# A change to a kernel

A Trainium2 kernel in raw Bass. Each change is traced through the code before it is run; then its result is given, and at the end why.

## The inputs

From the reference program:

~~~python
D_MODEL = 1024
BATCH = 1
SEQ = 512
DEPTH = 2
GRID_W = 64
CTX_LEN = 256
EPS = 1e-6
CONV_CH = 512
CONV_WIDTH = 31
N_HEADS = 8
QK_NOPE = 64
QK_ROPE = 32
V_HEAD = 64
Q_LORA = 256
KV_LORA = 128
ROPE_BASE = 10000.0
Q_BLOCK = 128
SC_CH = D_MODEL
SC_WIDTH = 3
N_EXPERTS = 64
TOP_K = 6
N_GROUPS = 8
TOPK_GROUPS = 4
D_EXPERT = 256
D_SHARED = 256
ROUTED_SCALE = 2.5
ROUTE_BLOCK = 128
N_EVEN = (DEPTH + 1) // 2
N_ODD = DEPTH // 2
IN_A = 2 * CONV_CH
IN_EVEN = IN_A + Q_LORA + KV_LORA + QK_ROPE
OUT_EVEN = CONV_CH + N_HEADS * V_HEAD
kernel_name = "hybrid_convmla_shortconv_moe_dit"
_drawn_inputs = setup_inputs
def setup_inputs(seed: int = 0) -> dict:
    key = jax.random.key(seed)
    ks = iter(jax.random.split(key, 40))
    def nrm(shape, scale):
        return jax.random.normal(next(ks), shape, jnp.float32) * scale
    def gain(shape):
        return 1.0 + nrm(shape, 0.05)
    D = D_MODEL
    return {
        "x": nrm((BATCH, SEQ, D), 1.0),
        "c": nrm((BATCH, D), 1.0),
        "ctx": nrm((BATCH, CTX_LEN, D), 1.0),
        "c_ctx": nrm((D,), 1.0),
        "ada_w": nrm((DEPTH, D, 6 * D), 0.5 * D ** -0.5),
        "ada_b": nrm((DEPTH, 6 * D), 0.02),
        "norm_mix_w": gain((DEPTH, D)),
        "norm_ffn_w": gain((DEPTH, D)),
        "ev_w_in": nrm((N_EVEN, D, IN_EVEN), D ** -0.5),
        "ev_conv_w": nrm((N_EVEN, CONV_WIDTH, 1, CONV_CH), CONV_WIDTH ** -0.5),
        "ev_conv_b": nrm((N_EVEN, CONV_CH), 0.02),
        "ev_ln_w": gain((N_EVEN, CONV_CH)),
        "ev_ln_b": nrm((N_EVEN, CONV_CH), 0.02),
        "ev_q_norm_w": gain((N_EVEN, Q_LORA)),
        "ev_kv_norm_w": gain((N_EVEN, KV_LORA)),
        "ev_w_uq": nrm((N_EVEN, Q_LORA, N_HEADS, QK_NOPE + QK_ROPE), Q_LORA ** -0.5),
        "ev_w_ukv": nrm((N_EVEN, KV_LORA, N_HEADS, QK_NOPE + V_HEAD), KV_LORA ** -0.5),
        "ev_w_out": nrm((N_EVEN, OUT_EVEN, D), OUT_EVEN ** -0.5),
        "od_w_in": nrm((N_ODD, D, 3 * SC_CH), D ** -0.5),
        "od_conv_w": nrm((N_ODD, SC_WIDTH, 1, SC_CH), SC_WIDTH ** -0.5),
        "od_w_out": nrm((N_ODD, SC_CH, D), SC_CH ** -0.5),
        "router_w": nrm((DEPTH, D, N_EXPERTS), D ** -0.5),
        "router_bias": nrm((DEPTH, N_EXPERTS), 0.01),
        "exp_w_gate": nrm((DEPTH, N_EXPERTS, D, D_EXPERT), D ** -0.5),
        "exp_w_up": nrm((DEPTH, N_EXPERTS, D, D_EXPERT), D ** -0.5),
        "exp_w_down": nrm((DEPTH, N_EXPERTS, D_EXPERT, D), D_EXPERT ** -0.5),
        "sh_w_gate": nrm((DEPTH, D, D_SHARED), D ** -0.5),
        "sh_w_up": nrm((DEPTH, D, D_SHARED), D ** -0.5),
        "sh_w_down": nrm((DEPTH, D_SHARED, D), D_SHARED ** -0.5),
        "final_norm_w": gain((D,)),
    }
def setup_inputs(seed=0):
    import zlib
    import numpy as np
    out = dict(_drawn_inputs(seed))
    spreads = {}
    factors = {'ev_q_norm_w': 2.899}
    for name, (base, spread) in spreads.items():
        noise = np.random.default_rng([zlib.crc32(name.encode()), seed]).standard_normal(out[name].shape)
        drawn = base * np.exp(spread * noise) if base else spread * noise
        out[name] = __import__('jax').numpy.asarray(drawn.astype(out[name].dtype))
    for name, factor in factors.items():
        out[name] = (out[name] * factor).astype(out[name].dtype)
    return out
~~~

## The kernel

This version passes the check below. Parts that the changes do not touch are left out, as marked.

~~~python
import concourse.bass as bass
from concourse import mybir
from contextlib import ExitStack
import numpy as np
P = 128
D = 1024
N = 512
NCTX = 256
KEYS = NCTX + N
KC = D // P
TT, TC = N // P, NCTX // P
CONV, TAPS = 512, 31
PAD = TAPS // 2
CC = CONV // P
HEADS, NOPE, ROPE, VH = 8, 64, 32, 64
QL, KVL = 256, 128
LAT = QL + KVL + ROPE
EXPERTS, TOPK, GROUPS, TOPG = 64, 6, 8, 4
# ... lines 19 to 29 left out
HB = 512
DEPTH = 2
UNIT = KC // 2 * 2 * DE
# ... lines 33 to 39 stand in the diff
        sem = lambda name: stack.enter_context(nc.semaphore(name))
        both = lambda name: [sem(f"{name}_{b}") for b in range(2)]
        layers = lambda name: [sem(f"{name}_l{l}") for l in range(DEPTH)]
        keep = lambda name, shape, dt=f32: stack.enter_context(nc.sbuf_tensor(name, shape, dt))
        h = keep("h", [P, TT, D])
        ident = keep("ident", [P, P])
        ones = keep("ones", [P, P])
        before = keep("before", [P, P])
        iota_row = keep("iota_row", [P, P])
# ... lines 49 to 58 stand in the diff
        b2b = keep("b2b", [P, D])
        def region():
            return ExitStack()
        rr = region()
        mr = lambda name, shape, dt=f32: rr.enter_context(nc.sbuf_tensor(name, shape, dt))
        score = mr("score", [P, TT, EXPERTS])
        sel = mr("sel", [P, TT, EXPERTS])
# ... lines 66 to 74 left out
        rbias = mr("rbias", [P, EXPERTS])
        nblk = mr("nblk", [P, EXPERTS])
        pend = mr("pend", [P, EXPERTS])
        bst = mr("bst", [P, EXPERTS])
        code = mr("code", [P, TT * TOPK])
        codei = mr("codei", [P, 2, TT * TOPK], i32)
        slotf = mr("slotf", [P, TT * TOPK])
# ... lines 82 to 90 stand in the diff
        rstd = keep("rstd", [P, 24])
        rope = keep("rope", [P, N])
# ... lines 93 to 97 left out
        m0 = lambda name, shape, dt=f32: r0.enter_context(nc.sbuf_tensor(name, shape, dt))
# ... lines 99 to 130 left out
        m0b = lambda name, shape, dt=f32: r0b.enter_context(nc.sbuf_tensor(name, shape, dt))
# ... lines 132 to 148 stand in the diff
        mm = lambda name, shape, dt=f32: rm.enter_context(nc.sbuf_tensor(name, shape, dt))
# ... lines 150 to 153 left out
        mr = lambda name, shape, dt=f32: rr.enter_context(nc.sbuf_tensor(name, shape, dt))
# ... lines 155 to 188 left out
        yl = ry.enter_context(nc.sbuf_tensor("yl", [P, 2, TOPK, D], f32))
# ... lines 190 to 192 left out
        pp = [stack.enter_context(nc.psum_tensor(f"pp{i}", [P, 2 * HB], f32)) for i in range(4)]
        bank = lambda i: pp[i // 2][:, (i % 2) * HB:(i % 2 + 1) * HB]
# ... lines 195 to 201 stand in the diff
        cw_ps = sem("cw_ps"); cw_out = sem("cw_out")
        wlat_in = sem("wlat_in"); wlat_swap = sem("wlat_swap"); wab_in = both("wab_in"); wab_used = sem("wab_used")
        wu_in = sem("wu_in"); wu_swap = sem("wu_swap"); wo_in = sem("wo_in")
        lat_ps = sem("lat_ps"); lat_out = sem("lat_out"); lat_sq = sem("lat_sq"); lat_var = sem("lat_var"); lat_std = sem("lat_std")
        lat_n = sem("lat_n"); latT_ps = sem("latT_ps"); latT_out = sem("latT_out")
# ... lines 207 to 212 left out
        q_ps = sem("q_ps"); qn_out = sem("qn_out"); qr_out = sem("qr_out")
        s_ps = sem("s_ps"); mx = sem("mx"); ex = sem("ex"); pt_ps = sem("pt_ps"); pt_out = sem("pt_out"); pv_ps = sem("pv_ps")
        o_out = sem("o_out"); oT_ps = sem("oT_ps"); oT_out = sem("oT_out")
        y_ps = sem("y_ps"); y_g = sem("y_g"); h_new = sem("h_new")
# ... lines 217 to 223 stand in the diff
        for name in ("w_in0 w_in1 w_in2 w_in3 w_in4 w_in5 x_in0 x_in1 yw0 yw1 ye0 ye1 yp0 yp1 xp0 x_used x_hi x_lo x_id y_id "
                     "gu_h gu s hm hp h_hi ho whg whd w_gu w_d fence").split():
            L[name] = [sem(name)] * DEPTH
        fin_o = sem("fin_o"); stored = sem("stored"); fw_in = sem("fw_in")
# ... lines 228 to 254 left out
        after = lambda b, i: (1, i) if b == 0 else (0, i + 1)
        prior = lambda b, i: (1, i - 1) if b == 0 else (0, i)
        Y3 = [y.rearrange("(t p e) d -> p t e d", p=P, e=8) for y in Y_dram]
        F3 = [f.rearrange("(t p) d -> p t d", p=P) for f in F_dram]
        adaw_d = [a["ada_w"][l].rearrange("(p k) n -> p k n", k=KC) for l in range(DEPTH)]
# ... lines 260 to 289 stand in the diff
                    sp.wait_ge(wab_used, ci - 1)
                for j in range(2):
                    sp.dma_start(wab[:, ci % 2, :, j, :], win_d[:, :, j * CONV + ci * P:j * CONV + (ci + 1) * P]).then_inc(wab_in[ci % 2], 16)
# ... lines 293 to 318 stand in the diff
                                 src.rearrange("(p k) n -> p k n", k=KC)[:, u * KC // 2:(u + 1) * KC // 2, :]).then_inc(s[f"w_in{r}"], 16)
# ... lines 320 to 363 left out
                for t in range(TT):
                    if t >= 2:
# ... lines 366 to 372 stand in the diff
            sp.dma_start(b2b[:, :], a["final_norm_w"].rearrange("(a n) -> a n", a=1).partition_broadcast(P).rearrange("p a d -> p (a d)")).then_inc(fw_in, 16)
# ... lines 374 to 377 left out
        @block.gpsimd
# ... lines 379 to 396 stand in the diff
                for half in range(2):
# ... lines 398 to 408 left out
            pool.wait_ge(krc_out, 1)
            pool.wait_ge(wu_swap, 4)
            pool.wait_ge(pool_set, 6)
            for b in range(2):
# ... lines 413 to 421 stand in the diff
                last = pool.value_load(last_loop_pair[0:1, 2 * l:2 * l + 1], min_val=10, max_val=MAXP - 2) + 1
# ... lines 423 to 432 left out
                def gather(b, i, behind):
# ... lines 434 to 437 left out
                    def rows(n):
# ... lines 439 to 462 left out
                    gather(b, 0, False)
# ... lines 464 to 469 stand in the diff
            mmul = nc.tensor.matmul
            def split_mm(o, lh, ll, rh, rl, start, stop):
# ... lines 472 to 504 stand in the diff
            for ci in range(SCC):
# ... lines 506 to 512 stand in the diff
                    if n == 0:
                        pe.wait_ge(rn_done, TT + TC)
                    if n >= 2:
                        pe.wait_ge(t_out, n - 1)
# ... lines 517 to 535 left out
            for ci in range(CC):
# ... lines 537 to 539 left out
                for j in range(2):
# ... lines 541 to 546 stand in the diff
                    ins = nc.tensor.transpose(bank(j)[:, t * P:(t + 1) * P], cqs[:, t, j:QL:2], ident[:, :])
# ... lines 548 to 552 left out
            for t in range(TT):
                ins = nc.tensor.transpose(bank(3)[:, t * P:(t + 1) * P], cqs[:, t, QL:], ident[:, :])
# ... lines 555 to 562 stand in the diff
                mmul(bank(4 + t % 2), ckvT[:, t * P:(t + 1) * P], wukv[:, :, NOPE:], start=True, stop=True).then_inc(v_ps, 1)
# ... lines 564 to 568 left out
            for hd in range(HEADS):
                if hd >= 1:
                    pe.wait_ge(pt_out, TT * hd)
# ... lines 572 to 577 stand in the diff
                pe.wait_ge(kn_out, hd + 1)
                pe.wait_ge(qn_out, hd + 1)
                pe.wait_ge(qr_out, hd + 1)
# ... lines 581 to 588 left out
                for t in range(TT):
# ... lines 590 to 601 stand in the diff
                    for j in range(KEYS // P):
# ... lines 603 to 620 left out
            def mix_out(l, left, n_chunks, wv, base):
                for n in range(2 * TT):
                    t, half = n // 2, n % 2
# ... lines 624 to 633 left out
            def experts(l):
# ... lines 635 to 684 left out
                for q in range(TT):
                    ins = mmul(bank(0)[:, 0:EXPERTS], ones[:, :], mask[:, q, :], start=(q == 0), stop=(q == TT - 1))
# ... lines 687 to 693 stand in the diff
                for n in range(TT * TOPK):
                    pe.wait_ge(s["hot"], at(l, "hot", 2 * (n + 1)))
                    mmul(bank(0)[:, 0:COLS], hot_s[:, n % 4, :], hot_b[:, n % 4, :], start=(n == 0), stop=(n == TT * TOPK - 1)).then_inc(s["hot_used"], 1)
# ... lines 697 to 717 left out
                run_blocks(pe, last, step)
# ... lines 719 to 725 stand in the diff
                if k >= 2:
                    pe.wait_ge(t_out, 2 * KC + k - 1)
# ... lines 728 to 741 left out
            wo1v = wo1.rearrange("p b k n -> p (b k n)").rearrange("p (c n) -> p c n", n=D)
# ... lines 743 to 745 left out
        def _(act):
            act.wait_ge(c_in, 32)
            nc.scalar.activation(csil[:, :, :], ccol[:, :, :], ACT.Silu).then_inc(csil_ok, 1)
# ... lines 749 to 775 stand in the diff
                w = QL + KVL if t < TT else KVL
                nc.scalar.activation(cqs[:, t, QL + KVL - w:], bank(2 + t % 2)[:, 0:w], ACT.Copy).then_inc(lat_out, 1)
# ... lines 778 to 787 left out
            for ci in range(CC):
                act.wait_ge(wab_used, ci + 1)
# ... lines 790 to 796 stand in the diff
            act.wait_ge(latT_ps, 4)
            nc.scalar.activation(ckvT[:, 0:NCTX], bank(2)[:, 0:NCTX], ACT.Copy, scale=kvw[:, 0:1]).then_inc(latT_out, 1)
            nc.scalar.activation(ckvT[:, NCTX:], bank(3), ACT.Copy, scale=kvw[:, 0:1]).then_inc(latT_out, 1)
# ... lines 800 to 802 left out
            for hd in range(HEADS):
# ... lines 804 to 807 left out
                for t in range(TT):
# ... lines 809 to 812 left out
                    nc.scalar.activation(pe_[:, n % 2, :], pp[n % 2][:, 0:KEYS], ACT.Exp, bias=stat[:, n % 4, 0:1],
                                         accum_out=stat[:, n % 4, 1:2]).then_inc(ex, 1)
# ... lines 815 to 828 left out
            for ci in range(CC):
                act.wait_ge(dn, ci + 1)
                nc.scalar.activation(catT[:, 0, ci, :], cy[:, ci, :], ACT.Silu, scale=cvw[:, ci, TAPS + 1:TAPS + 2],
                                     bias=cvw[:, ci, TAPS + 2:TAPS + 3]).then_inc(ca_out, 1)
            def experts(l):
# ... lines 834 to 840 stand in the diff
                nc.scalar.activation(rwh[:, :, :], rw[:, :, :], ACT.Copy).then_inc(s["rw_hi"], 1)
# ... lines 842 to 904 left out
            for t in range(TT):
                act.wait_ge(L["hfin"][0], TT)
# ... lines 907 to 913 stand in the diff
                if ci >= 2:
                    act.wait_ge(z_out, ci - 1)
                nc.scalar.activation(cgs[:, ci % 2, :], bank(2 + 3 * (ci % 2) + 1), ACT.Copy).then_inc(cg_out, 1)
# ... lines 917 to 923 left out
        def _(dve):
# ... lines 925 to 928 left out
            def link(ins):
# ... lines 930 to 958 stand in the diff
                V.tensor_scalar(rn[:, t, :], h[:, t, :] if t < TT else hc[:, t - TT, :], rstd[:, t:t + 1], None, ALU.mult).then_inc(rn_done, 1)
# ... lines 960 to 966 stand in the diff
            link(V.tensor_scalar(rstd[:, k0:k0 + TT + TC], ssq[:, k0:k0 + TT + TC], 1.0 / KVL, EPS, ALU.mult, ALU.add))
            V.reciprocal(rstd[:, q0:k0 + TT + TC], rstd[:, q0:k0 + TT + TC]).then_inc(lat_var, 1)
# ... lines 969 to 977 left out
            V.tensor_tensor(krT[R0:R1, NCTX:], rt[R0:R1, 0, :], rt[R0:R1, 1, :], ALU.add).then_inc(kr_out, 1)
            dve.wait_ge(pool_set, 6)
# ... lines 980 to 985 stand in the diff
                    link(V.tensor_scalar(cy[:, ci, :], vpad[:, ci, 0:N], cvw[:, ci, 0:1], cvw[:, ci, TAPS:TAPS + 1], ALU.mult, ALU.add))
# ... lines 987 to 995 left out
            for hd in range(HEADS):
# ... lines 997 to 1005 left out
                for t in range(TT):
# ... lines 1007 to 1009 left out
                    for _ in range(4):
# ... lines 1011 to 1016 stand in the diff
                pass
# ... lines 1018 to 1025 left out
            dve.wait_ge(cstd, 1)
            dve.wait_ge(d_done, CC)
# ... lines 1028 to 1034 stand in the diff
                    V.tensor_tensor(tmp[:, n % 2, :], bank(base + n % 2), g1b[:, cols], ALU.mult).then_inc(y_g, 1)
                    dve.wait_ge(y_g, 2 * TT * l + n + 1)
                    V.tensor_tensor(h[:, t, cols], h[:, t, cols], tmp[:, n % 2, :], ALU.add).then_inc(h_new, 1)
            residual(0, rt, 4)
            def bc(ap, shape):
# ... lines 1040 to 1048 stand in the diff
                    V.tensor_tensor(acc[:, t, :], acc[:, t, :], b2b[:, :], ALU.add).then_inc(s["f_done"], 1)
                dve.wait_ge(s["rw_hi"], at(l, "rw_hi", 1))
# ... lines 1051 to 1120 left out
                link(V.tensor_tensor_scan(pend[:, :], ones[:, 0:EXPERTS], nblk[:, :], 0.0, ALU.mult, ALU.add))
                link(V.tensor_scalar(junk_e[:, :], pend[:, :], iota_part[:, 0:1], None, ALU.is_le, ALU.add, accum_out=becol[:, :]))
# ... lines 1123 to 1130 stand in the diff
                link(V.tensor_reduce(code[:, :].rearrange("p (t k) -> p t k", k=TOPK), eqw[:, :, :, :], AX.X, ALU.add))
# ... lines 1132 to 1152 left out
                    V.tensor_scalar(hot_s[:, n % 4, :], iota_row[:, :], slotf[:, n:n + 1], None, ALU.is_equal).then_inc(s["hot"], 1)
                    V.tensor_scalar(hot_b[:, n % 4, :], iota_row[:, 0:COLS], blkf[:, n:n + 1], pair_val[:, t, k:k + 1], ALU.is_equal, ALU.mult).then_inc(s["hot"], 1)
                dve.wait_ge(s["be_ps"], at(l, "be_ps", 1))
                V.tensor_scalar(etab[:, :], bank(1)[0:1, 256:256 + COLS], float(EXPERTS - 1), None, ALU.min).then_inc(s["tables"], 1)
                link(V.tensor_scalar(last_loop_pair[:, 2 * l + 1:2 * l + 2], pend[0:1, EXPERTS - 1:EXPERTS], -3.0, None, ALU.add))
                V.tensor_scalar(last_loop_pair[:, 2 * l:2 * l + 1], last_loop_pair[:, 2 * l + 1:2 * l + 2], 1, None, ALU.logical_shift_right).then_inc(s["tables"], 1)
                dve.wait_ge(s["hot_used"], at(l, "hot_used", TT * TOPK))
                V.tensor_scalar(vtab[:, :], bank(0)[:, 0:COLS], float(EMPTY), None, ALU.add).then_inc(s["tables"], 1)
                dve.wait_ge(s["tables"], at(l, "tables", 3))
                V.tensor_scalar(ttab[:, :], vtab[:, :], 3, None, ALU.logical_shift_right).then_inc(s["tables"], 1)
# ... lines 1163 to 1166 left out
                def rows_lo(b, i):
                    for g in range(2):
                        dve.wait_ge(s["x_hi"], 2 * cn.n(b, i) + g + 1)
                        part = slice(g * KC // 2, (g + 1) * KC // 2)
# ... lines 1171 to 1198 left out
                for t in range(TT):
                    dve.wait_ge(s[f"yl_in{t % 2}"], at(l, f"yl_in{t % 2}", 16 * (t // 2 + 1)))
# ... lines 1201 to 1206 stand in the diff
            stats(0, TT, D, 3 * TT + TC, var_done)
# ... lines 1208 to 1214 stand in the diff
                dve.wait_ge(cg_out, ci + 1)
                dve.wait_ge(u3_ps, 3 * ci + 2)
                V.tensor_tensor(zz[:, b, 1:N + 1], bank(2 + 3 * b + 2), cgs[:, b, :], ALU.mult).then_inc(z_out, 1)
# ... lines 1218 to 1234 left out
def constants():
    half = ROPE // 2
# ... lines 1237 to 1240 left out
    cos, sin = np.cos(ang), np.sin(ang)
# ... lines 1242 to 1251 stand in the diff
    nc = bacc.Bacc("TRN2", target_bir_lowering=False, num_devices=1)
    arrays = {name: np.ascontiguousarray(inputs[name]) for name in NAMES}
# ... lines 1254 to 1261 stand in the diff
~~~

## The check

Each version is built for the chip and then run in the instruction-level simulator with its race detector on. The run must end, and the outputs must be finite and agree with the reference within bounds. A version can fail by a data race, a semaphore race, a deadlock, NaN or inf, wrong values, a read of memory that it has not written, or a refusal by the build. The simulator fills memory that was never written with NaN and refuses most reads of bytes that still belong to an earlier tile.

## Change 1, to the kernel above

~~~diff
--- before.py
+++ after.py
@@ -33,7 +33,7 @@
 def build(nc, a, out, scratch):
     f32, f32r, i32, u32 = mybir.dt.float32, mybir.dt.float32r, mybir.dt.int32, mybir.dt.uint32
     ALU, ACT, AX = mybir.AluOpType, mybir.ActivationFunctionType, mybir.AxisListType
-    F_dram, Y_dram = scratch
+    F_dram, Y_dram, M_dram = scratch
     x, c, ctx_in, c_ctx = a["x"], a["c"], a["ctx"], a["c_ctx"]
     stack = ExitStack()
     with stack:
@@ -49,10 +49,10 @@
         iota_part = keep("iota_part", [P, 1])
         pair_val = keep("pair_val", [P, TT, 8])
         one_over = keep("one_over", [P, P])
-        first_row = keep("first_row", [2, P])
         ccol = keep("ccol", [P, 2, KC])
         csil = keep("csil", [P, 2, KC])
-        acol = keep("acol", [P, 2, KC, 2])
+        acol = keep("acol", [P, 2, 2, KC])
+        nwcol = keep("nwcol", [P, DEPTH, KC])
         g1b = keep("g1b", [P, D])
         g2b = keep("g2b", [P, D])
         a2b = keep("a2b", [P, D])
@@ -82,9 +82,10 @@
         blkf = mr("blkf", [P, TT * TOPK])
         junk_e = mr("junk_e", [P, EXPERTS])
         rr.close()
-        nrow = keep("nrow", [2, D])
-        mrow = keep("mrow", [2, 2, D])
-        adab = keep("adab", [P, 2, HB])
+        nrow = keep("nrow", [P, D])
+        mrow = keep("mrow", [2, 2, HB])
+        adab = keep("adab", [2, 2, HB])
+        rt = keep("rt", [P, 2, HB])
         adaw = keep("adaw", [P, 2, KC, HB])
         last_loop_pair = keep("last_loop_pair", [1, 2 * DEPTH], i32)
         ssq = keep("ssq", [P, 24])
@@ -132,17 +133,17 @@
         catT = m0b("catT", [P, 2, CC, N])
         oo = m0b("oo", [P, TT, HEADS * VH])
         r0b.close()
-        rt = adab
         wo0 = adaw
         r1 = region()
         m1 = lambda name, shape, dt=f32: r1.enter_context(nc.sbuf_tensor(name, shape, dt))
         rn1 = m1("rn1", [P, TT, D])
         aT1 = m1("aT1", [P, KC, N])
-        w3 = m1("w3", [P, 3, KC, 3, P])
         zz = m1("zz", [P, 2, N + 2])
         cgs = m1("cgs", [P, 2, N])
         zt = m1("zt", [P, 2, N])
         oT1 = m1("oT1", [P, SCC, N])
+        gap1 = m1("gap1", [P, D - 4])
+        w3 = m1("w3", [P, 3, KC, 3, P])
         r1.close()
         wo1 = adaw
         rm = region()
@@ -195,7 +196,7 @@
         c_in = sem("c_in"); x_in = sem("x_in"); hc_in = sem("hc_in"); const_in = sem("const_in"); rows_in = sem("rows_in")
         q_const = sem("q_const"); pool_set = sem("pool_set")
         ada_in = both("ada_in"); ada_ps = sem("ada_ps"); ada_row = sem("ada_row")
-        ada_gain = sem("ada_gain"); ada_out_ps = sem("ada_out_ps"); ada_col = sem("ada_col"); ada_out = sem("ada_out"); nrow_in = sem("nrow_in")
+        mod_st = both("mod_st"); acol_in = sem("acol_in"); ada_col = sem("ada_col"); g1_in = sem("g1_in"); ab_in = sem("ab_in"); g2_in = sem("g2_in")
         csil_ok = sem("csil_ok")
         sq_done = sem("sq_done"); var_done = sem("var_done"); std_done = sem("std_done"); rn_done = sem("rn_done")
         t_ps = sem("t_ps"); t_out = sem("t_out")
@@ -217,7 +218,7 @@
         w3_in = [sem(f"w3_in{i}") for i in range(3)]
         u3_ps = sem("u3_ps"); cg_out = sem("cg_out"); z_out = sem("z_out"); o1_out = sem("o1_out")
         PER = {"f_done": TT, "f_stored": 16 * TT, "fT_ps": KC, "fT_out": KC, "lg_ps": 1, "sc_out": 1, "rt": 1,
-               "rk_in": 1, "rk_ps": 1, "hot": 2 * TT * TOPK, "hot_used": TT * TOPK, "tables": 4, "be_ps": 1, "rconst_in": 32,
+               "rk_in": 1, "rk_ps": 1, "places": 1, "hot": 2 * TT * TOPK, "hot_used": TT * TOPK, "tables": 4, "be_ps": 1, "rconst_in": 32,
                "rw_hi": 1, "rw_lo": 1, "fT_hi": KC, "comb": TT * TOPK, "hfin": TT, "yl_in0": 16 * TT // 2, "yl_in1": 16 * TT // 2}
         L = {name: [sem(name)] * DEPTH for name in PER}
         at = lambda l, name, n: PER[name] * l + n
@@ -260,30 +261,24 @@
         win_d = a["ev_w_in"][0].rearrange("(p k) n -> p k n", k=KC)
         w3_d = a["od_w_in"][0].rearrange("(p k) (j n) -> p k j n", k=KC, j=3)
         NSEC = 6
-        LAST_ROW = (1, 4)
+        SH1, SC1, G1, SH2, SC2, G2 = range(NSEC)
+        CHUNKS = 2 * NSEC
+        FIRST = 4
+        MID = 4
         @block.sync
         def _(sp):
             sp.dma_start(ccol[:, 0, :], c.rearrange("a (p k) -> (a p) k", k=KC)).then_inc(c_in, 16)
             sp.dma_start(ccol[:, 1, :], c_ctx.rearrange("(p k) -> p k", k=KC)).then_inc(c_in, 16)
             sp.dma_start(h[:, :, :], x[0].rearrange("(t p) d -> p t d", p=P)).then_inc(x_in, 16)
             sp.dma_start(hc[:, :, :], ctx_in[0].rearrange("(t p) d -> p t d", p=P)).then_inc(hc_in, 16)
-            def load_ada(l):
-                def load_norm(name, which):
-                    if which + 2 * l:
-                        sp.wait_ge(ada_gain, which + 2 * l)
-                    sp.dma_start(nrow[:, :], a[name][l:l + 1, :].partition_broadcast(2).rearrange("p a d -> p (a d)")).then_inc(nrow_in, 16)
-                load_norm("norm_mix_w", 0)
-                for n in range(2 * NSEC):
-                    m = 2 * NSEC * l + n
-                    if m >= 2:
-                        sp.wait_ge(ada_row, m - 1)
-                    if n == 8:
-                        load_norm("norm_ffn_w", 1)
-                    if l and n == 0:
-                        sp.wait_ge(h_new, 2 * TT)
-                    sp.dma_start(adaw[:, m % 2, :, :], adaw_d[l][:, :, n * HB:(n + 1) * HB]).then_inc(ada_in[m % 2], 16)
-                    sp.dma_start(adab[0:2, m % 2, :], a["ada_b"][l:l + 1, n * HB:(n + 1) * HB].partition_broadcast(2).rearrange("p a d -> p (a d)")).then_inc(ada_in[m % 2], 16)
-            load_ada(0)
+            def load_ada(m):
+                l, n = m // CHUNKS, m % CHUNKS
+                if m >= 2:
+                    sp.wait_ge(ada_row, m - 1)
+                sp.dma_start(adaw[:, m % 2, :, :], adaw_d[l][:, :, n * HB:(n + 1) * HB]).then_inc(ada_in[m % 2], 16)
+                sp.dma_start(adab[:, m % 2, :], a["ada_b"][l:l + 1, n * HB:(n + 1) * HB].partition_broadcast(2).rearrange("p a d -> p (a d)")).then_inc(ada_in[m % 2], 16)
+            for m in range(FIRST):
+                load_ada(m)
             sp.dma_start(wlat[:, :, 0:LAT], win_d[:, :, 2 * CONV:]).then_inc(wlat_in, 16)
             for ci in range(CC):
                 if ci >= 2:
@@ -293,26 +288,32 @@
                 if ci == 1:
                     sp.dma_start(wuq[:, :, :, 0:NOPE + ROPE], a["ev_w_uq"][0].rearrange("(p j) h d -> p j h d", j=2)).then_inc(wu_in, 16)
                     sp.dma_start(wukv[:, :, :], a["ev_w_ukv"][0]).then_inc(wu_in, 16)
-            sp.wait_ge(ada_row, 2 * NSEC)
+                    load_ada(FIRST)
+                    load_ada(FIRST + 1)
+            for m in range(FIRST + 2, DEPTH * CHUNKS):
+                load_ada(m)
             wo0v = wo0.rearrange("p b k n -> p (b k n)").rearrange("p (c n) -> p c n", n=D)
+            sp.wait_ge(ada_row, DEPTH * CHUNKS - 1)
             sp.dma_start(wo0v[:, 0:CC, :], a["ev_w_out"][0, 0:CONV, :].rearrange("(c p) n -> p c n", p=P)).then_inc(wo_in, 16)
+            sp.wait_ge(ada_row, DEPTH * CHUNKS)
             sp.dma_start(wo0v[:, CC:2 * CC, :], a["ev_w_out"][0, CONV:, :].rearrange("(p c) n -> p c n", c=CC)).then_inc(wo_in, 16)
+            def load_wo():
+                wo1v = wo1.rearrange("p b k n -> p (b k n)").rearrange("p (c n) -> p c n", n=D)
+                sp.dma_start(wo1v, a["od_w_out"][0].rearrange("(c p) n -> p c n", p=P)).then_inc(wo_in, 16)
             def load_short_conv():
                 for ci in range(SCC):
-                    if ci < 3:
-                        if ci == 0:
-                            sp.wait_ge(L["hfin"][0], TT)
-                    else:
+                    if ci == 3:
+                        load_wo()
+                    if ci >= 3:
                         sp.wait_ge(u3_ps, 3 * (ci - 2))
                     for j in range(3):
                         sp.dma_start(w3[:, ci % 3, :, j, :], w3_d[:, :, j, ci * P:(ci + 1) * P]).then_inc(w3_in[ci % 3], 16)
-                sp.wait_ge(ada_row, 4 * NSEC)
-                wo1v = wo1.rearrange("p b k n -> p (b k n)").rearrange("p (c n) -> p c n", n=D)
-                sp.dma_start(wo1v, a["od_w_out"][0].rearrange("(c p) n -> p c n", p=P)).then_inc(wo_in, 16)
             def experts(l):
                 s = {k: v[l] for k, v in L.items()}
                 sp.wait_ge(h_new, 2 * TT * (l + 1))
                 sp.dma_start(rw[:, :, :], a["router_w"][l].rearrange("(p k) e -> p k e", k=KC)).then_inc(s["rconst_in"], 16)
+                for b in range(2):
+                    sp.wait_ge(mod_st[b], 16 * CHUNKS * DEPTH // 2)
                 sp.dma_start(rbias[:, :], a["router_bias"][l:l + 1, :].partition_broadcast(P).rearrange("p a d -> p (a d)")).then_inc(s["rconst_in"], 16)
                 def half(r, name, j, u, src):
                     sp.dma_start(raw(r)[:, j * (UNIT // 2):(j + 1) * (UNIT // 2)].rearrange("p (k n) -> p k n", n=DE),
@@ -366,7 +367,6 @@
                         sp.wait_ge(s["comb"], at(l, "comb", TOPK * (t - 1)))
                     sp.dma_start(yl[:, t % 2, :, :], Y3[l][:, t, 0:TOPK, :]).then_inc(s[f"yl_in{t % 2}"], 16)
             experts(0)
-            load_ada(1)
             load_short_conv()
             experts(1)
             sp.wait_ge(L["hfin"][1], 2 * TT)
@@ -379,18 +379,38 @@
         def _(pool):
             for dst, name in ((ident, "k_ident"), (before, "k_before"), (rope, "k_rope")):
                 pool.dma_start(dst[:, :], a[name]).then_inc(const_in, 16)
-            pool.dma_start(first_row[:, :], a["k_first"]).then_inc(const_in, 16)
             pool.dma_start(crow[0:TAPS, :], a["ev_conv_w"][0].rearrange("t a n -> t (a n)")).then_inc(rows_in, 16)
             for j, name in enumerate(("ev_conv_b", "ev_ln_w", "ev_ln_b")):
                 pool.dma_start(crow[TAPS + j:TAPS + j + 1, :], a[name]).then_inc(rows_in, 16)
             pool.dma_start(orow[:, :], a["od_conv_w"][0].rearrange("t a n -> t (a n)")).then_inc(rows_in, 16)
             pool.dma_start(qnw[:, :], a["ev_q_norm_w"].rearrange("a (p j) -> p (a j)", j=2)).then_inc(q_const, 16)
             pool.dma_start(kvw[:, :], a["ev_kv_norm_w"].rearrange("a p -> p a")).then_inc(q_const, 16)
+            pool.dma_start(nwcol[:, :, :], a["norm_mix_w"].rearrange("l (p k) -> p l k", k=KC)).then_inc(q_const, 16)
             nc.gpsimd.memset(ones[:, :], 1.0).then_inc(pool_set, 1)
             nc.gpsimd.memset(one_over[:, :], 1.0 / CONV).then_inc(pool_set, 1)
             nc.gpsimd.iota(iota_row[:, :], pattern=[[1, P]], base=0, channel_multiplier=0, allow_small_or_imprecise_dtypes=True).then_inc(pool_set, 1)
             nc.gpsimd.iota(iota_part[:, :], pattern=[[0, 1]], base=0, channel_multiplier=1, allow_small_or_imprecise_dtypes=True).then_inc(pool_set, 1)
             nc.gpsimd.iota(pair_val[:, :, :], pattern=[[8 * P, TT], [1, 8]], base=-EMPTY, channel_multiplier=8, allow_small_or_imprecise_dtypes=True).then_inc(pool_set, 1)
+            def store_rows(m0, m1):
+                for m in range(m0, m1):
+                    pool.wait_ge(ada_row, m + 1)
+                    n = m % CHUNKS
+                    pool.dma_start(M_dram[m // CHUNKS][:, n * HB:(n + 1) * HB], mrow[:, m % 2, :]).then_inc(mod_st[m % 2], 16)
+            def rows_stored(m):
+                for b in range(2):
+                    pool.wait_ge(mod_st[b], 16 * m // 2)
+            def load_columns(l):
+                for sct in (SH1, SC1):
+                    pool.dma_start(acol[:, sct, :, :], M_dram[l][:, sct * D:(sct + 1) * D].rearrange("r (p k) -> p r k", k=KC)).then_inc(acol_in, 16)
+            def load_row(l, sct, dst, signal):
+                pool.dma_start(dst[:, :], M_dram[l][0:1, sct * D:(sct + 1) * D].partition_broadcast(P).rearrange("p a d -> p (a d)")).then_inc(signal, 16)
+            def load_ffn_rows(l):
+                load_row(l, SH2, b2b, ab_in)
+                load_row(l, SC2, a2b, ab_in)
+                pool.dma_start(nrow[:, :], a["norm_ffn_w"][l:l + 1, :].partition_broadcast(P).rearrange("p a d -> p (a d)")).then_inc(ab_in, 16)
+            store_rows(0, FIRST)
+            rows_stored(FIRST)
+            load_columns(0)
             pool.wait_ge(wlat_in, 16)
             q8 = ROPE // 4
             for ax in range(2):
@@ -413,9 +433,20 @@
                 if b:
                     pool.wait_ge(kr_copy, b)
                 nc.gpsimd.tensor_copy(kT[NOPE:NOPE + ROPE, b, :], krT[NOPE:NOPE + ROPE, :]).then_inc(kr_copy, 1)
+            store_rows(FIRST, CHUNKS)
+            rows_stored(CHUNKS)
+            load_row(0, G1, g1b, g1_in)
+            load_ffn_rows(0)
+            load_row(0, G2, g2b, g2_in)
+            store_rows(CHUNKS, DEPTH * CHUNKS)
+            rows_stored(DEPTH * CHUNKS)
+            pool.wait_ge(t_out, 2 * KC)
+            load_columns(1)
             def experts(l):
                 s = {k: v[l] for k, v in L.items()}
                 pool.wait_ge(h_new, 2 * TT * (l + 1))
+                if l + 1 < DEPTH:
+                    load_row(l + 1, G1, g1b, g1_in)
                 pool.wait_ge(kr_copy, 2)
                 pool.wait_ge(s["tables"], at(l, "tables", 4))
                 pool.wait_ge(s["f_stored"], at(l, "f_stored", 16 * TT))
@@ -464,6 +495,9 @@
                 run_blocks(pool, last, step)
                 scatter(1, last, True)
             experts(0)
+            load_ffn_rows(1)
+            pool.wait_ge(L["hfin"][0], TT)
+            load_row(1, G2, g2b, g2_in)
             experts(1)
         @block.tensor
         def _(pe):
@@ -472,33 +506,14 @@
                 mmul(o, lh, rh, start=start, stop=False)
                 mmul(o, lh, rl, start=False, stop=False)
                 return mmul(o, ll, rh, start=False, stop=stop)
-            def ada(l):
-                for sct in range(NSEC):
-                    for half in range(2):
-                        m = 2 * NSEC * l + 2 * sct + half
-                        pe.wait_ge(ada_in[m % 2], 32 * (m // 2 + 1))
-                        if m >= 2:
-                            pe.wait_ge(ada_row, m - 1)
-                        for k in range(KC):
-                            ins = mmul(bank(m % 2)[0:2, :], csil[:, :, k], adaw[:, m % 2, k, :], start=(k == 0), stop=(k == KC - 1))
-                        ins.then_inc(ada_ps, 1)
-                    m = NSEC * l + sct
-                    g = 2 * l + sum(q <= sct for q in LAST_ROW)
-                    pe.wait_ge(ada_gain, g) if sct in LAST_ROW else pe.wait_ge(ada_row, 2 * (m + 1))
-                    if sct < 2:
-                        if l or sct:
-                            pe.wait_ge(ada_col, 2 * l + sct)
-                        for k in range(KC):
-                            ins = mmul(bank(2)[:, 2 * k:2 * k + 2], mrow[:, m % 2, k:D:KC], ident[0:2, 0:2], start=True, stop=True)
-                        ins.then_inc(ada_out_ps, 1)
-                    else:
-                        for half in range(2):
-                            n = 8 * l + 2 * (sct - 2) + half
-                            if n >= 2:
-                                pe.wait_ge(ada_out, n - 1)
-                            ins = mmul(bank(4 + half), first_row[:, :], mrow[:, m % 2, half * HB:(half + 1) * HB], start=True, stop=True)
-                            ins.then_inc(ada_out_ps, 1)
-            pe.wait_ge(const_in, 64)
+            def ada_part(m, k0, k1, o):
+                if k0 == 0:
+                    pe.wait_ge(ada_in[m % 2], 32 * (m // 2 + 1))
+                for k in range(k0, k1):
+                    ins = mmul(o[0:2, :], csil[:, :, k], adaw[:, m % 2, k, :], start=(k == 0), stop=(k == KC - 1))
+                if k1 == KC:
+                    ins.then_inc(ada_ps, 1)
+            pe.wait_ge(const_in, 48)
             pe.wait_ge(rows_in, 80)
             for ci in range(CC):
                 ins = nc.tensor.transpose(bank(6)[:, ci * 40:ci * 40 + TAPS + 3], crow[:, ci * P:(ci + 1) * P], ident[0:TAPS + 3, 0:TAPS + 3])
@@ -506,7 +521,11 @@
                 ins = nc.tensor.transpose(bank(6)[:, 256 + ci * 4:256 + ci * 4 + 3], orow[:, ci * P:(ci + 1) * P], ident[0:3, 0:3])
             ins.then_inc(cw_ps, 1)
             pe.wait_ge(csil_ok, 1)
-            ada(0)
+            for m in range(FIRST):
+                if m >= 2:
+                    pe.wait_ge(ada_row, m - 1)
+                ada_part(m, 0, KC, bank(m % 2))
+            pe.wait_ge(ada_row, FIRST)
             for k in range(KC):
                 for part in range(2):
                     n = 2 * k + part
@@ -541,6 +560,12 @@
                     for k in range(KC):
                         ins = mmul(bank(6 + j), wab[:, ci % 2, k, j, :], aT[:, k, NCTX:], start=(k == 0), stop=(k == KC - 1))
                     ins.then_inc(u_ps if j == 0 else wab_used, 1)
+            pe.wait_ge(kr_out, 1)
+            pe.wait_ge(krc_out, 1)
+            for m in range(FIRST, FIRST + MID):
+                if m >= FIRST + 2:
+                    pe.wait_ge(ada_row, m - 1)
+                ada_part(m, 0, KC, bank(4 + m % 2))
             pe.wait_ge(lat_n, 2 * TT + TC)
             for j in range(2):
                 for t in range(TT):
@@ -555,8 +580,7 @@
             ins.then_inc(latT_ps, 1)
             pe.wait_ge(wu_in, 32)
             pe.wait_ge(latT_out, 4)
-            pe.wait_ge(kr_out, 1)
-            pe.wait_ge(krc_out, 1)
+            pe.wait_ge(ada_row, FIRST + MID)
             for t in range(TT + TC):
                 if t >= 2:
                     pe.wait_ge(vv_out, t - 1)
@@ -572,6 +596,7 @@
                 for n0, nn in ((0, HB), (HB, KEYS - HB)):
                     ins = mmul(pp[3][0:NOPE, n0:n0 + nn], wukv[:, hd, 0:NOPE], ckvT[:, n0:n0 + nn], start=True, stop=True)
                 ins.then_inc(kn_ps, 1)
+                pe.wait_ge(ada_row, FIRST + MID + 2 * hd)
                 for j in range(2):
                     ins = mmul(bank(5), wuq[:, j, hd, :], cqT[:, j, :], start=(j == 0), stop=(j == 1))
                 ins.then_inc(q_ps, 1)
@@ -590,12 +615,17 @@
                     n = hd * TT + t
                     if t + 1 < TT:
                         scores(t + 1)
+                    m, k0 = FIRST + MID + n // 2, n % 2 * KC // 2
+                    if n % 2 == 0:
+                        pe.wait_ge(ada_row, m)
+                    ada_part(m, k0, k0 + KC // 4, bank(5))
                     pe.wait_ge(ex, n + 1)
                     if n >= 1:
                         pe.wait_ge(pt_out, n)
                     for j in range(KEYS // P):
                         ins = nc.tensor.transpose(pp[3][:, j * P:(j + 1) * P], pe_[:, n % 2, j * P:(j + 1) * P], ident[:, :])
                     ins.then_inc(pt_ps, 1)
+                    ada_part(m, k0 + KC // 4, k0 + KC // 2, bank(5))
                     pe.wait_ge(pt_out, n + 1)
                     if n >= 1:
                         pe.wait_ge(o_out, n)
@@ -687,7 +717,7 @@
                 ins.then_inc(s["rk_ps"], 1)
                 tile_down(0)
                 tile_down(1)
-                pe.wait_ge(s["rt"], at(l, "rt", 1))
+                pe.wait_ge(s["places"], at(l, "places", 1))
                 mmul(bank(1)[0:1, 256:256 + COLS], becol[0:COLS, :], ident[0:COLS, 0:COLS], start=True, stop=True).then_inc(s["be_ps"], 1)
                 tile_gu(2)
                 tile_gu(3)
@@ -719,7 +749,6 @@
                 hidden_T(1, cn.block(1, last))
                 down(1, cn.block(1, last), cn.split(1, last, 2))
             experts(0)
-            ada(1)
             for k in range(KC):
                 if k == 0:
                     pe.wait_ge(rn_done, TT + TC + TT)
@@ -749,27 +778,22 @@
             def squares(src, n0, cols):
                 for n, (row, junk) in enumerate(src):
                     nc.scalar.activation(junk, row, ACT.Square, accum_out=ssq[:, n0 + n:n0 + n + 1]).then_inc(sq_done, 1)
-            def ada(l):
-                for n in range(8):
-                    dst = (g1b, b2b, a2b, g2b)[n // 2]
-                    act.wait_ge(ada_out_ps, 10 * l + 2 + n + 1)
-                    nc.scalar.activation(dst[:, (n % 2) * HB:(n % 2 + 1) * HB], bank(4 + n % 2), ACT.Copy).then_inc(ada_out, 1)
             act.wait_ge(x_in, 16)
             act.wait_ge(hc_in, 16)
             squares([(h[:, t, :], rn[:, t, :]) for t in range(TT)] + [(hc[:, t, :], rn[:, TT + t, :]) for t in range(TC)], 0, D)
             act.wait_ge(var_done, 1)
             nc.scalar.activation(rstd[:, 0:TT + TC], rstd[:, 0:TT + TC], ACT.Sqrt).then_inc(std_done, 1)
-            ada(0)
             def modulate_T(k0, ks, parts, dst, n0):
                 for k in range(ks):
                     for part in range(parts):
                         n = n0 + parts * k + part
                         act.wait_ge(t_ps, n + 1)
                         if n == n0:
-                            act.wait_ge(ada_col, 2 * (n0 > 0) + 2)
+                            act.wait_ge(acol_in, 64 if n0 else 32)
+                            act.wait_ge(ada_col, 2 if n0 else 1)
                         o = dst[:, k, NCTX:] if parts == 2 and part == 0 else (dst[:, k, 0:NCTX] if part else dst[:, k, :])
                         nc.scalar.activation(o, bank(n % 2)[:, 0:(NCTX if part else N)], ACT.Identity,
-                                             scale=acol[:, 1, k, part:part + 1], bias=acol[:, 0, k, part:part + 1]).then_inc(t_out, 1)
+                                             scale=acol[:, 1, part, k:k + 1], bias=acol[:, 0, part, k:k + 1]).then_inc(t_out, 1)
             modulate_T(0, KC, 2, aT, 0)
             for t in range(TT + TC):
                 act.wait_ge(lat_ps, t + 1)
@@ -790,7 +814,7 @@
                 if ci >= 2:
                     act.wait_ge(v_out, ci - 1)
                 nc.scalar.activation(csg[:, ci % 2, :], bank(7), ACT.Sigmoid).then_inc(sg_out, 1)
-            act.wait_ge(q_const, 32)
+            act.wait_ge(q_const, 48)
             for j in range(2):
                 act.wait_ge(latT_ps, j + 1)
                 nc.scalar.activation(cqT[:, j, :], bank(j), ACT.Copy, scale=qnw[:, j:j + 1]).then_inc(latT_out, 1)
@@ -834,7 +858,7 @@
                 s = {k: v[l] for k, v in L.items()}
                 for t in range(TT):
                     act.wait_ge(h_new, 2 * (TT * l + t + 1))
-                    nc.scalar.activation(yl[:, 1, 2 + t, :], h[:, t, :], ACT.Square, accum_out=ssq[:, t:t + 1]).then_inc(sq_done, 1)
+                    nc.scalar.activation(yl[:, 0, t, :] if l else yl[:, 1, 2 + t, :], h[:, t, :], ACT.Square, accum_out=ssq[:, t:t + 1]).then_inc(sq_done, 1)
                 act.wait_ge(var_done, 2 + 2 * l)
                 nc.scalar.activation(rstd[:, 0:TT], rstd[:, 0:TT], ACT.Sqrt).then_inc(std_done, 1)
                 act.wait_ge(s["rconst_in"], at(l, "rconst_in", 32))
@@ -907,7 +931,6 @@
                 nc.scalar.activation(rn1[:, t, :], h[:, t, :], ACT.Square, accum_out=ssq[:, t:t + 1]).then_inc(sq_done, 1)
             act.wait_ge(var_done, 3)
             nc.scalar.activation(rstd[:, 0:TT], rstd[:, 0:TT], ACT.Sqrt).then_inc(std_done, 1)
-            ada(1)
             modulate_T(0, KC, 1, aT1, 2 * KC)
             for ci in range(SCC):
                 act.wait_ge(u3_ps, 3 * ci + 1)
@@ -930,29 +953,22 @@
                 mark(ins)
                 dve.wait_ge(chain, steps[0])
             V = nc.vector
-            cum = (1, 2, 4, 6, 8, 10)
             def stats(n0, n1, width, squares, done):
                 if squares:
                     dve.wait_ge(sq_done, squares)
                 link(V.tensor_scalar(rstd[:, n0:n1], ssq[:, n0:n1], 1.0 / width, EPS, ALU.mult, ALU.add))
                 V.reciprocal(rstd[:, n0:n1], rstd[:, n0:n1]).then_inc(done, 1)
-            def ada(l):
-                for sct in range(NSEC):
-                    sg_ = NSEC * l + sct
-                    if sg_ >= 2:
-                        dve.wait_ge(ada_out_ps, 10 * l + cum[sct - 2] if sct >= 2 else 10 * (l - 1) + cum[sct + 4])
-                    for half in range(2):
-                        m = 2 * sg_ + half
-                        dve.wait_ge(ada_ps, m + 1)
-                        V.scalar_tensor_tensor(mrow[:, sg_ % 2, half * HB:(half + 1) * HB], bank(m % 2)[0:2, :], 1.0 if sct in LAST_ROW else 0.0,
-                                               adab[0:2, m % 2, :], ALU.add, ALU.add).then_inc(ada_row, 1)
-                    if sct in LAST_ROW:
-                        dve.wait_ge(ada_row, 2 * sg_ + 2)
-                        dve.wait_ge(nrow_in, 16 * (2 * l + LAST_ROW.index(sct) + 1))
-                        V.tensor_tensor(mrow[:, sg_ % 2, :], mrow[:, sg_ % 2, :], nrow[:, :], ALU.mult).then_inc(ada_gain, 1)
-                    if sct < 2:
-                        dve.wait_ge(ada_out_ps, 10 * l + sct + 1)
-                        V.tensor_copy(acol[:, sct, :, :], bank(2)[:, 0:2 * KC].rearrange("p (k j) -> p k j", j=2)).then_inc(ada_col, 1)
+            def ada_row_of(m, src):
+                dve.wait_ge(ada_ps, m + 1)
+                if m >= 2:
+                    dve.wait_ge(mod_st[m % 2], 16 * (m // 2))
+                V.tensor_tensor(mrow[:, m % 2, :], src[0:2, :], adab[:, m % 2, :], ALU.add).then_inc(ada_row, 1)
+            def column_gains(l):
+                dve.wait_ge(q_const, 48)
+                dve.wait_ge(acol_in, 32 * (l + 1))
+                for r in range(2):
+                    ins = V.scalar_tensor_tensor(acol[:, SC1, r, :], acol[:, SC1, r, :], 1.0, nwcol[:, l, :], ALU.add, ALU.mult)
+                ins.then_inc(ada_col, 1)
             stats(0, TT + TC, D, TT + TC, var_done)
             dve.wait_ge(std_done, 1)
             for t in range(TT + TC):
@@ -960,7 +976,9 @@
             dve.wait_ge(cw_ps, 1)
             V.tensor_copy(cvw[:, :, :], bank(6)[:, 0:CC * 40].rearrange("p (c n) -> p c n", n=40)[:, :, 0:TAPS + 3]).then_inc(cw_out, 1)
             V.tensor_copy(odw[:, :, :], bank(6)[:, 256:256 + SCC * 4].rearrange("p (c n) -> p c n", n=4)[:, :, 0:3]).then_inc(cw_out, 1)
-            ada(0)
+            for m in range(FIRST):
+                ada_row_of(m, bank(m % 2))
+            column_gains(0)
             dve.wait_ge(lat_sq, 2 * TT + TC)
             q0, k0 = 8, 8 + TT
             mark(V.tensor_scalar(rstd[:, q0:k0], ssq[:, q0:k0], 1.0 / QL, EPS, ALU.mult, ALU.add))
@@ -980,6 +998,8 @@
             for ci in range(CC):
                 dve.wait_ge(sg_out, ci + 1)
                 V.tensor_tensor(vpad[:, ci, PAD:PAD + N], bank(6), csg[:, ci % 2, :], ALU.mult).then_inc(v_out, 1)
+            for m in range(FIRST, FIRST + MID):
+                ada_row_of(m, bank(4 + m % 2))
             def conv_steps():
                 for ci in range(CC):
                     dve.wait_ge(v_out, ci + 1)
@@ -1011,6 +1031,8 @@
                         next(conv, None)
                     dve.wait_ge(ex, n + 1)
                     link(V.reciprocal(stat[:, n % 4, 2:3], stat[:, n % 4, 1:2]))
+                    if n % 2:
+                        ada_row_of(FIRST + MID + n // 2, bank(5))
                     dve.wait_ge(pv_ps, n + 1)
                     V.tensor_scalar(oo[:, t, hd * VH:(hd + 1) * VH], bank(4)[:, 0:VH], stat[:, n % 4, 2:3], None, ALU.mult).then_inc(o_out, 1)
             for _ in conv:
@@ -1028,7 +1050,7 @@
             for ci in range(CC):
                 V.tensor_tensor(cy[:, ci, :], cy[:, ci, :], csg[:, 0, :], ALU.mult).then_inc(dn, 1)
             def residual(l, tmp, base):
-                dve.wait_ge(ada_out, 8 * l + 2)
+                dve.wait_ge(g1_in, 16 * (l + 1))
                 for n in range(2 * TT):
                     t, cols = n // 2, slice(n % 2 * HB, (n % 2 + 1) * HB)
                     dve.wait_ge(y_ps, 2 * TT * l + n + 1)
@@ -1040,9 +1062,10 @@
                 return ap.to_broadcast(shape)
             def experts(l):
                 s = {k: v[l] for k, v in L.items()}
+                dve.wait_ge(ab_in, 48 * (l + 1))
+                link(V.scalar_tensor_tensor(a2b[:, :], a2b[:, :], 1.0, nrow[:, :], ALU.add, ALU.mult))
                 stats(0, TT, D, TT + TC + TT + 2 * TT * l, var_done)
                 dve.wait_ge(std_done, 2 + 2 * l)
-                dve.wait_ge(ada_out, 8 * l + 8)
                 dve.wait_ge(h_new, 2 * TT * (l + 1))
                 for t in range(TT):
                     link(V.scalar_tensor_tensor(acc[:, t, :], h[:, t, :], rstd[:, t:t + 1], a2b[:, :], ALU.mult, ALU.mult))
@@ -1123,8 +1146,9 @@
                 V.tensor_tensor(bst[:, :], pend[:, :], nblk[:, :], ALU.subtract).then_inc(s["rt"], 1)
                 dve.wait_ge(s["rt"], at(l, "rt", 1))
                 link(V.tensor_scalar(bst[:, :], bst[:, :], float(P), None, ALU.mult))
-                link(V.tensor_tensor(sel[:, :, :], bank(1)[:, 0:TT * EXPERTS].rearrange("p (t e) -> p t e", e=EXPERTS),
-                                     bc(bst[:, :].unsqueeze(1), [P, TT, EXPERTS]), ALU.add))
+                V.tensor_tensor(sel[:, :, :], bank(1)[:, 0:TT * EXPERTS].rearrange("p (t e) -> p t e", e=EXPERTS),
+                                bc(bst[:, :].unsqueeze(1), [P, TT, EXPERTS]), ALU.add).then_inc(s["places"], 1)
+                dve.wait_ge(s["places"], at(l, "places", 1))
                 for t in range(TT):
                     ins = V.tensor_tensor(eqw[:, t, :, :], eq[:, t, :, :], bc(sel[:, t, :].unsqueeze(1), full[:1] + full[2:]), ALU.mult)
                 link(ins)
@@ -1201,6 +1225,8 @@
                     for k in range(TOPK):
                         V.scalar_tensor_tensor(acc[:, t, :], yl[:, t % 2, k, :], wts[:, t, k:k + 1], acc[:, t, :], ALU.mult, ALU.add).then_inc(s["comb"], 1)
                         dve.wait_ge(s["comb"], at(l, "comb", TOPK * t + k + 1))
+                    if t == 0:
+                        dve.wait_ge(g2_in, 16 * (l + 1))
                     link(V.tensor_tensor(acc[:, t, :], acc[:, t, :], g2b[:, :], ALU.mult))
                     V.tensor_tensor(h[:, t, :], h[:, t, :], acc[:, t, :], ALU.add).then_inc(s["hfin"], 1)
             experts(0)
@@ -1208,7 +1234,7 @@
             dve.wait_ge(std_done, 3)
             for t in range(TT):
                 V.tensor_scalar(rn1[:, t, :], h[:, t, :], rstd[:, t:t + 1], None, ALU.mult).then_inc(rn_done, 1)
-            ada(1)
+            column_gains(1)
             link(V.memset(zz[:, :, :], 0.0))
             for ci in range(SCC):
                 b = ci % 2
@@ -1242,10 +1268,8 @@
     rope = np.zeros((P, N), np.float32)
     rope[NOPE:NOPE + ROPE] = np.stack([cos, cos], 1).reshape(ROPE, N)
     rope[NOPE + ROPE:] = np.stack([-sin, sin], 1).reshape(ROPE, N)
-    first = np.zeros((2, P), np.float32)
-    first[0] = 1.0
     return {"k_ident": np.eye(P, dtype=np.float32), "k_before": np.triu(np.ones((P, P), np.float32), 1),
-            "k_rope": rope, "k_first": first}
+            "k_rope": rope}
 def kernel(**inputs):
     import concourse.bacc as bacc
     from concourse.bass_utils import run_bass_kernel_spmd
@@ -1254,8 +1278,8 @@
     arrays.update(constants())
     aps = {name: nc.dram_tensor(f"in_{name}", v.shape, mybir.dt.from_np(v.dtype), kind="ExternalInput").ap() for name, v in arrays.items()}
     out = nc.dram_tensor("out", (1, N, D), mybir.dt.float32, kind="ExternalOutput").ap()
-    scratch = [[nc.dram_tensor(f"{name}{l}", (rows, D), mybir.dt.float32, kind="Internal").ap() for l in range(DEPTH)]
-               for name, rows in (("rows_for_experts", N), ("rows_of_experts", N * 8))]
+    scratch = [[nc.dram_tensor(f"{name}{l}", shape, mybir.dt.float32, kind="Internal").ap() for l in range(DEPTH)]
+               for name, shape in (("rows_for_experts", (N, D)), ("rows_of_experts", (N * 8, D)), ("modulation", (2, 6 * D)))]
     build(nc, aps, out, scratch)
     result = run_bass_kernel_spmd(nc, [{f"in_{name}": v for name, v in arrays.items()}], core_ids=[0])
     return result.results[0]["out"]
~~~

### Trace

**Step 1. The diff in order.**
- `scratch` gains `M_dram`, two `(2, 6*D)` arrays.
- `first_row` goes. `acol` becomes `[P,2,2,KC]`, and `nwcol` is new.
- `nrow` becomes `[P,D]`, `mrow` `[2,2,HB]`, `adab` `[2,2,HB]`, and `rt` gets its own `[P,2,HB]`.
- `r1` moves `w3` last, behind `gap1`.
- New semaphores: `mod_st`, `acol_in`, `g1_in`, `ab_in`, `g2_in`, and `places`, counted per layer. Gone: `ada_gain`, `ada_out_ps`, `ada_out`, `nrow_in`.
- SP: all 24 ada chunks load early, `wo0` loads in halves, `w3` and `wo1` lose waits, and a `mod_st` wait stands before `rbias`.
- Pool: stores rows to DRAM, then loads columns and broadcast rows.
- PE: chunks 0–3 in banks 0/1, 4–7 in banks 4/5, 8–23 inside attention in bank 5.
- ACT: new waits, `acol` index order, another junk place in layer 1.
- DVE: `ada_row_of`, `column_gains`, new gain waits, `places`.
- Host: `k_first` removed, scratch shapes changed.

**Step 2. Space.** `nrow`+`mrow`+`adab` were 4096+8192+4096 = 16384 B per partition. With `rt` they are now 4096 × 4 = 16384 B, so `adaw` keeps its place. `r1` grows by 4080 B; the total cannot be formed.

**Step 3. Chunks 0–3.** SP m=2 waits `ada_row` 1 and m=3 waits 2. PE m=2 waits `ada_row` 1, so bank 0 has been read. DVE m=2 waits `mod_st[0]` 16 (store 0), and m=3 waits `mod_st[1]` 16. Pool's store m waits `ada_row` m+1. Can two stores share one count? Store m+2 needs row m+2, and DVE writes that row only after store m reached its full 16. One store per parity is in flight, so the counts are exact.

**Step 4. Columns.** `rows_stored(4)` waits 32 on each parity, which covers chunks 0–3 = SH1 and SC1. The view `r (p k) -> p r k` gives `[P,2,8]`, as `acol[:, sct, :, :]` needs. Element p·8+k matches the earlier `k:D:KC`. Row 0 is `c` and part 0 reads it. `column_gains` waits `q_const` 48, three DMAs with `nwcol`, and `acol_in` 32. ACT waits `acol_in` 32 and `ada_col` 1. For layer 1, Pool waits `t_out` 16, so all 16 reads by `modulate_T` are over before `load_columns(1)`; the next counts are 64 and 2. Both orders hold.

**Step 5. Constants.** `const_in` now receives 3 × 16 = 48 and PE waits 48. No printed wait still asks for 64. Whether an omitted line does cannot be seen.

**Step 6. Chunks 4–7.** SP loads 4 and 5 at `ci == 1`, with waits `ada_row` 3 and 4, which need nothing later from SP. PE writes banks 4/5 after `kr_out` and `krc_out`, the same waits that used to guard `v_ps` there. For m=6, PE waits `ada_row` 5 and DVE waits `mod_st[0]` 48, which is store 4. Pool reaches store 4 after `krc_out`, `wu_swap` and the `kr_copy` copies. Could that loop back? `kr_out` precedes DVE's chunk work, and the copies read `krT`, so no printed wait depends on chunk 6. `v_ps` then waits `ada_row` 8, which frees both banks.

**Step 7. Attention, bank 5.** n=0: m=8, k 0–2, then 2–4 after the transposes. n=1: k0 = 1·8//2 = 4, then 4–6 and 6–8, with `ada_ps` 9. DVE at n=1 takes row 8 after `ex` 2. n=2: PE waits `ada_row` 9 and m=9 starts. n=31: m=8+15=23, row 24. `start` is true only at k=0. Does anything clear bank 5 in between? Scores use `pp[n % 2]` (banks 0–3), transposes `pp[3]`, P·V bank 4. The q matmul waits `ada_row` 8+2·hd, and chunk 8+2·hd follows `qn_out` and `qr_out` hd+1. Where the output transposes land is left out.

**Step 8. A cycle at n=1?** DVE waits `ada_ps` 9 before it awaits `pv_ps` 2. PE issues that increment before it waits `pt_out` 2 and `o_out` 1; DVE gave `o_out` 1 at n=0. At a new head PE waits for row 8+2·hd, whose matmuls it already issued at t=3. No cycle forms.

**Step 9. `adaw` reuse.** Chunk m overwrites slot m%2 after `ada_row` m−1, so chunk m−2 is done, its `adab` read too. `wo0v[:, 0:CC]` is 4×1024 floats = slot 0 and waits 23 (chunk 22 read). The second half waits 24. `wo_in` totals stay 32 and 48. Bank 5's last chunk read precedes DVE's `o_out` 32, which comes before the last oT transposes.

**Step 10. Broadcast rows.** `g1b` for layer 1 waits `h_new` 8, at which point all residual multiplies of layer 0 are over. `b2b` and `a2b` for layer 1 come after `tables`, which DVE reaches after its uses in `f`. `g2b` waits `hfin` 4, the end of every layer 0 multiply. DVE waits 16(l+1), 48(l+1) and 16(l+1). The source rows lie behind `rows_stored(24)`.

**Step 11. `nrow` over the router region.** `nrow` lies where `score`, `sel` and others lie. Layer 1's `nrow` lands while DVE may still read `wts`. Does `wts` lie there? The passing version's SP wrote the same bytes, on partitions 0–1, after its last `yl` load, which waits only `comb` 12; tiles 2 and 3 were unfinished. A tile spanning these bytes would have raced already. The new load comes earlier, right after the last scatter is issued, so an index table in those bytes would be exposed; its allocation is not printed. Router scratch proper is finished at `tables` 4. The stores out of `mrow` are covered before `rbias` by `mod_st` 16·24//2 = 192 = 12·16.

**Step 12. Early `w3` and `wo1`.** The wait for `hfin` is gone, so DVE may still combine tiles 2–3. Bytes before `w3` in `r1`, padding aside: 16384·3 + 4112 + 4096·2 + 4080 = 65536. `yl` is 49152 B and an `acc` of `[P,TT,D]` is 16384 B, 65536 together; by these sizes, padding aside, the gap puts `w3` right behind them. The region bases are omitted. Expert weights above that are finished once `yl` loads, since they need the scattered outputs. `wo1` into slot 0 has the order the old chunk 12 load had. Slot 1 starts 32 KiB into the shared area, and the printed router tiles are small.

**Step 13. Junk in layer 1.** `yl[:, 0, t, :]` is the first 16 KiB of `yl`. If `yl` shares the base, that is `rn1`; if it starts 16 KiB later, `aT1`. Both are dead once `h_new` of layer 1 appears, while the old place would meet `zz`, `cgs`, `zt` or `oT1`.

**Step 14. `places`.** DVE increments it after reading bank 1 columns 0–255; PE writes `bank(1)[0:1, 256:…]` after it. That orders a same-bank read and write, which the Trainium skill's PSUM page says must be kept apart by bank and quadrant. One increment per layer matches `PER`.

**Step 15. Operands.** The row add has one PSUM input and an SBUF output on partitions 0–1. Every operand of the gain ops is in SBUF from partition 0, and DMAs touch only SBUF and DRAM.

**Step 16. Weighing.** No printed line gives a fault. The riskiest new access is the `w3` and `wo1` load during the combine. The 65536-byte placement closes the first part; the old chunk 12 order closes half of the second. Remaining risk is a race through an unseen alias, then a stale `const_in` count. The forecast is a pass.

Verdict before the run: it passes the check (chance of passing: 77 in 100).

### Result

The version passed the check.

## Why change 1 passed

A near version failed with a data race:

~~~text
RaceCondition: Single-core race (core 0)
WRITE(rbias) without proper synchronization with prior op READ(mrow) that updates mod_st_0 to 192, but this WRITE only waited on mod_st_0 >= 176. Both are SDMA packets (numbered per (queue, engine) ring, over the whole run, in the order their producers registered them): prior is packets on SWDGE queue 0 (qPoolDynamic) engines 0,1 (#40 on engine 0); current is packets on HWDGE queue of SP (qSPDynamicHW) engines 0,1,2,3,4,5,6,7,8,9,10,11,12,13,14,15 (#66 on engine 0): different DMA queues, and nothing but a waited semaphore orders packets across queues. Remedy: wait the earlier DMA's semaphore b [cut]
[cut]
~~~

From that version to this one:

~~~diff
--- before.py
+++ after.py
@@ -313,4 +313,6 @@
                 sp.wait_ge(h_new, 2 * TT * (l + 1))
                 sp.dma_start(rw[:, :, :], a["router_w"][l].rearrange("(p k) e -> p k e", k=KC)).then_inc(s["rconst_in"], 16)
+                for b in range(2):
+                    sp.wait_ge(mod_st[b], 16 * CHUNKS * DEPTH // 2)
                 sp.dma_start(rbias[:, :], a["router_bias"][l:l + 1, :].partition_broadcast(P).rearrange("p a d -> p (a d)")).then_inc(s["rconst_in"], 16)
                 def half(r, name, j, u, src):
@@ -857,5 +859,5 @@
                 for t in range(TT):
                     act.wait_ge(h_new, 2 * (TT * l + t + 1))
-                    nc.scalar.activation(yl[:, 1, 2 + t, :], h[:, t, :], ACT.Square, accum_out=ssq[:, t:t + 1]).then_inc(sq_done, 1)
+                    nc.scalar.activation(yl[:, 0, t, :] if l else yl[:, 1, 2 + t, :], h[:, t, :], ACT.Square, accum_out=ssq[:, t:t + 1]).then_inc(sq_done, 1)
                 act.wait_ge(var_done, 2 + 2 * l)
                 nc.scalar.activation(rstd[:, 0:TT], rstd[:, 0:TT], ACT.Sqrt).then_inc(std_done, 1)
~~~

The easiest place to break is the reuse of `mrow` bytes. The router region is closed with `rr.close()` before `mrow` is kept, and the near version's message shows that `rbias` covers `mrow` bytes. Pool's stores read `mrow` and add 16 to `mod_st[m % 2]`. Chunks 0 to 23 give 12 stores per parity, so the last even store, m=22, brings `mod_st_0` to 192.

Without the added wait, SP's `rbias` load had only indirect knowledge. `sp.wait_ge(ada_row, DEPTH * CHUNKS)` proves that DVE wrote row 22, and DVE had waited `mod_st[0]` for 16 * (22 // 2) = 176. That covers the stores up to m=20 and not store 22. The message says exactly this: `rbias` "only waited on mod_st_0 >= 176" against a read that updates it to 192, on another DMA queue.

The added `sp.wait_ge(mod_st[b], 16 * CHUNKS * DEPTH // 2)` waits for 192 on both parities. The rule, in the message and in the Trainium skill's DMA page, is that only a waited completion semaphore orders DMAs across queues.

The other differing line moves layer 1's square junk to `yl[:, 0, t, :]`. The printed message names no access there, so its effect is not shown separately; a clash with live `r1` tiles is likely.

On a chip. No chip run of this version is shown, and a pass in the simulator leaves that open.

The trace in hindsight. Step 11 decided it: it counted 192 = 12·16 and placed that wait before `rbias`. Step 16 ranked the `w3` and `wo1` loads as riskier and did not name this one.

Step 2 is false in "so `adaw` keeps its place". The four buffers do still total 16384 B, but before them `first_row` (512 B) went and `nwcol` (64 B) came, so by these sizes `adaw` moves down 448 B, padding aside.

Steps 12 and 13 rested on region bases that are left out, step 11 on the unseen place of `wts` and the index tables, and step 7 on the unseen target of the output transposes. The pass settles for the simulator that these aliases and the early loads raise no race, and that no stale `const_in` count stops the run.

To carry over. When a buffer becomes the source of DMA stores and its bytes are later loaded from another queue, check that the load waits for the last store's completion count, because the producer's reuse wait proves only the store before it on that semaphore.
